# A change to a kernel

A Trainium2 kernel in raw Bass. Each change is traced through the code before it is run; then its result is given, and at the end why.

## The inputs

From the reference program:

~~~python
D_MODEL = 1024
BATCH = 1
SEQ = 256
DEPTH = 1
GRID_W = 64
CTX_LEN = 256
N_HEADS = 8
N_KV_HEADS = 2
HEAD_DIM = 128
ROPE_THETA = 10000.0
Q_BLOCK = 128
CONV_DIM = 512
CONV_WIDTH = 31
FFN_DIM = 2816
FFN_CONV_WIDTH = 3
EPS = 1e-6
Q_DIM = N_HEADS * HEAD_DIM
KV_DIM = N_KV_HEADS * HEAD_DIM
IN_DIM = Q_DIM + 2 * KV_DIM + 2 * CONV_DIM + 2 * D_MODEL
SPLITS = (Q_DIM, Q_DIM + KV_DIM, Q_DIM + 2 * KV_DIM, Q_DIM + 2 * KV_DIM + 2 * CONV_DIM)
CHUNK = 64
HEAD_DIM_2 = 64
H_SB = 8
H_CH = 8
W_SB = H_SB * HEAD_DIM_2
W_CH = H_CH * HEAD_DIM_2
MIX_WIDTH = W_SB + W_CH
LOOKBACK = 8
BAND = (LOOKBACK + 1) * CHUNK
REL_CLIP = 128
D_FF = 2816
PLE_DIM = 256
NEG_INF = -1e30
_drawn_inputs = setup_inputs
def setup_inputs(seed=0):
    out = dict(first_inputs(seed))
    for name, value in second_inputs(seed + 1).items():
        if name != "x":
            out[name + "_2"] = value
    return out
def setup_inputs(seed=0):
    import zlib
    import numpy as np
    out = dict(_drawn_inputs(seed))
    spreads = {}
    factors = {'ctx': 3.254,
     'norm1_g': 8.0,
     'q_norm_g': 8.0,
     'k_norm_g': 8.0,
     'conv_dw_b': 6.132,
     'conv_ln_g': 23.648,
     'conv_ln_b': 23.872,
     'norm2_g': 6.739,
     'ffn_dw_b': 8.0,
     'rel_bias_2': 7.431,
     'g_ffn2_pre_2': 2.803,
     'g_ffn2_post_2': 4.09,
     'g_ple_post_2': 3.073}
    for name, (base, spread) in spreads.items():
        noise = np.random.default_rng([zlib.crc32(name.encode()), seed]).standard_normal(out[name].shape)
        drawn = base * np.exp(spread * noise) if base else spread * noise
        out[name] = __import__('jax').numpy.asarray(drawn.astype(out[name].dtype))
    for name, factor in factors.items():
        out[name] = (out[name] * factor).astype(out[name].dtype)
    return out
~~~

## The kernel

This version passes the check below. Parts that the changes do not touch are left out, as marked.

~~~python
from contextlib import ExitStack
import numpy as np
import concourse.bass as bass
from concourse import mybir
P = 128
D = 1024
KD = D // P
T = 256
TT = T // P
HD = 128
NH = 8
NKV = 2
CD = 512
# ... lines 14 to 18 left out
F = 2816
KF = F // P
NPAIR = KF // 2
H2 = 8
HD2 = 64
W2 = H2 * HD2
EPS = 1e-6
CH = 2048
NR = 4
SC = 3 * P
GH = 4
# ... lines 30 to 38 left out
_n = 0
for _name, _rows in VROWS:
# ... lines 41 to 52 stand in the diff
        STAGES.append((f"pv{_h - 1}", 0, 1))
    _turn = []
    for _ in range(MOD_PER_HEAD[_h]):
        _block, _k = MOD_BLOCKS[1 + len(MOD_AT) // KD], len(MOD_AT) % KD
# ... lines 57 to 65 left out
STAGES += [("qa", 2, 2), ("ka", 2, 2), ("va", 2, 2), ("qb", 2, 2), ("stick0", 0, 1), ("kb", 2, 2),
# ... lines 67 to 74 stand in the diff
for _name, _nc, _na in STAGES:
    SPLIT[_name], ACC[_name] = _s, len(BANK)
# ... lines 77 to 83 left out
    for _ in range(_na):
        BANK.append(_free)
# ... lines 86 to 92 stand in the diff
USED = []
_u = 0
# ... lines 95 to 101 stand in the diff
            _u += 1
            USED.append(("chunk_used", _u))
        elif _name in TOKEN_STAGES:
# ... lines 105 to 111 left out
FREED = {}
def _freed(stage, sem, first):
# ... lines 114 to 121 stand in the diff
    FREED[ACC["u"] + _j] = ("conv_in", _j // 2 + 1)
# ... lines 123 to 126 left out
for _j in range(4):
# ... lines 128 to 131 left out
for _n in range(3):
    for _j in range(22):
        FREED[ACC[f"up{_n}"] + _j] = ("h_full", NPAIR * _n + _j // 2 + 1)
for _n, _name in enumerate(("down1", "wout2", "down2")):
    _freed(_name, "f_y", 4 * _n + 1)
for _n, _name in enumerate(("qa", "ka", "qb", "kb")):
# ... lines 138 to 140 left out
for _n in range(2):
    _freed(f"stick{_n}", "stick_o", _n + 1)
    _freed(f"band{_n}", "band_o", _n + 1)
# ... lines 144 to 151 stand in the diff
sc_ready nm_ready p_exp p_rec p_scaled pt_ps pt_done a_hi a_lo g_raw g_sig yb_done ya_done mg_full mg_hi mg_lo
# ... lines 153 to 157 left out
def build(nc, a):
    ctx = ExitStack()
    with ctx:
        def sb(name, shape, dt=F32, where=ctx):
            return where.enter_context(nc.sbuf_tensor(name, shape, dt))
        raw = [sb(f"raw{i}", [P, CH]) for i in range(NR)]
        whi = [sb(f"whi{i}", [P, CH], F32R) for i in range(NR)]
        wlo = [sb(f"wlo{i}", [P, CH], F32R) for i in range(NR)]
        X = sb("X", [P, TT, D])
        XN = sb("XN", [P, TT, D])
        FULL = sb("FULL", [P, KD, T])
        xhi = sb("x_hi", [P, KD, T], F32R)
        xlo = sb("x_lo", [P, KD, T], F32R)
        consts = sb("consts", [P, C_END])
        vt = sb("vt", [P, 3, P])
        sct = sb("sct", [P, KD, 32])
        modv = sb("modv", [P, 16, 2])
        mod2 = sb("mod2", [P, 32])
        gainA = sb("gainA", [P, 3, KD])
        small = sb("small", [P, 160])
        ss, ri = small[:, 0:2], small[:, 2:4]
        fss, fri = small[:, 4:6], small[:, 6:8]
        qss, qri = small[:, 8:40], small[:, 40:72]
# ... lines 181 to 183 left out
        minus_half = small[:, 136:137]
# ... lines 185 to 198 stand in the diff
        ph1.close()
# ... lines 200 to 207 left out
        qk2t = [sb(f"qk2_{n}", [P, H2 // 2, T], F32, ph3) for n in ("qa", "ka", "qb", "kb")]
# ... lines 209 to 211 left out
        ph3.close()
# ... lines 213 to 224 stand in the diff
        def accb(i):
            return acc[:, BANK[i], :]
        def half(buf, t):
            flat = buf[:, :, :].rearrange("p a b -> p (a b)")
# ... lines 229 to 276 stand in the diff
                kind.append(("mod_used", mods))
# ... lines 278 to 284 left out
        block = ctx.enter_context(nc.Block())
        @block.sync
        def _(sp):
            def slot_free(c):
# ... lines 289 to 311 stand in the diff
                    pair_load(q // 2, q)
                with sp.Fori(1, 5) as m:
                    for q in range(4):
                        sp.wait_ge(s["lo_done"], SPLIT[name] + 4 * m + q - NR + 1)
# ... lines 316 to 320 left out
        def _(pool):
            n_chain = [0]
            def chain(ins):
                n_chain[0] += 1
                ins.then_inc(s["pool_chain"], 1)
                pool.wait_ge(s["pool_chain"], n_chain[0])
# ... lines 327 to 330 left out
            chain(pool.memset(conv_x[:, :, T + PAD:T + 2 * PAD], 0.0))
# ... lines 332 to 338 stand in the diff
                for t in range(TT):
                    pool.tensor_tensor(rope[:, w, t * HD:(t + 1) * HD], g_,
                                       consts[:, C_COS + t * HD:C_COS + (t + 1) * HD], ALU.mult)
                    chain(pool.tensor_tensor(
                        rope[:, w + 1, t * HD:(t + 1) * HD].rearrange("p (i two) -> p i two", two=2), gsw,
                        consts[:, C_SIN + t * HD:C_SIN + (t + 1) * HD].rearrange("p (i two) -> p i two", two=2),
                        ALU.mult))
# ... lines 346 to 368 stand in the diff
                return v.rearrange("p (k n) -> p k n", n=1).broadcast_to([P, v.shape[1], T])
# ... lines 370 to 446 left out
        def _(pe):
            def chunk_ready(n):
                pe.wait_ge(s["lo_done"], n + 1)
# ... lines 450 to 454 left out
            def product(out, xh, xl, wh, wl, x_stationary, start, stop):
                if x_stationary:
                    pe.matmul(out, xh, wh, start=start, stop=False)
                    pe.matmul(out, xh, wl, start=False, stop=False)
                    return pe.matmul(out, xl, wh, start=False, stop=stop)
                pe.matmul(out, wh, xh, start=start, stop=False)
                pe.matmul(out, wh, xl, start=False, stop=False)
                return pe.matmul(out, wl, xh, start=False, stop=stop)
# ... lines 463 to 472 left out
            def tiles_stage(si, i, xh=xhi, xl=xlo, kt=KD, banks=1, n=None):
                chunk_ready(si)
                for b in range(banks):
# ... lines 476 to 482 stand in the diff
                        k_ready(c)
                def multiply(c, x, order):
                    w = [r[(si0 + c) % NR][:, :].rearrange("p (k n) -> p k n", k=kt) for r in (whi, wlo)]
                    xh, xl, t = stats[x]
                    for k, b in order:
# ... lines 488 to 490 left out
                        mm = product(accb(i0 + x * nb + b), xh[:, kk, t * P:(t + 1) * P],
                                     xl[:, kk, t * P:(t + 1) * P], w[0][:, k, b * 512:(b + 1) * 512],
                                     w[1][:, k, b * 512:(b + 1) * 512], True, kk == 0, kk == total - 1)
# ... lines 494 to 499 stand in the diff
                    ready(c)
                    for x in range(len(stats)):
                        mm = multiply(c, x, by_row)
# ... lines 503 to 508 stand in the diff
                    if x == 0:
                        ready(chunks - 1)
                    multiply(chunks - 1, x, by_bank)
            def mod_chunk(block, k, c):
                i = MOD_ACC[block]
                pe.wait_ge(landed[c % NR], 16 * (c // NR + 1))
                if k == 0:
                    bank_free(i)
                for b in range(MB):
                    mm = pe.matmul(acc[32 * b:32 * b + 32, MOD_BANK, :], sct[:, k, :],
# ... lines 519 to 525 stand in the diff
                mm.then_inc(s["mod_ps"], 1)
            def transpose_tokens(n, source, ready="xn_ready", first=None, tiles=range(KD)):
                for t in range(TT):
                    pe.wait_ge(s[ready], (TT * n if first is None else first) + t + 1)
                    for k in tiles:
                        mm = pe.transpose(tp[:, k // 2, (k % 2) * T + t * P:(k % 2) * T + (t + 1) * P],
                                          source[:, t, k * P:(k + 1) * P], ident)
# ... lines 533 to 547 stand in the diff
                if u >= 4:
                    pe.wait_ge(s["q_t"], u - 3)
# ... lines 550 to 565 stand in the diff
            for j in range(2, 4):
                rope_transposes(4 + j)
            def scores(h):
                for t in range(TT):
                    if h == 0:
                        pe.wait_ge(s["q_t"], 8)
# ... lines 572 to 639 left out
                tiles_stage(SPLIT["convout"] + j, ACC["convout"] + 2 * j, cvt_hi, cvt_lo, KC, 2)
# ... lines 641 to 645 left out
            token_stage(SPLIT["wout"], ACC["wout"], 4, 2, 2, x_tiles, KD,
                        lambda c: pe.wait_ge(s["mg_lo"], c + 1))
# ... lines 648 to 729 left out
            token_stage(SPLIT["va"], ACC["va"], 2, 4, 1, x_tiles, KD)
# ... lines 731 to 738 left out
            token_stage(SPLIT["vb"], ACC["vb"], 2, 4, 1, x_tiles, KD)
# ... lines 740 to 785 left out
            token_stage(SPLIT["wout2"], ACC["wout2"], 4, 2, 2, x_tiles, KD, mixer_ready)
# ... lines 787 to 801 left out
            token_stage(SPLIT["gate"], ACC["gate"], 4, 2, 2, x_tiles, KD, lambda c: x_ready(7, c))
        @block.scalar
        def _(act):
# ... lines 805 to 811 left out
            def splits_to(n):
                while n_split[0] < min(n, N_SPLIT):
                    si = n_split[0]
                    c = chunk_of[si]
                    split(si % NR, c % NR, 16 * (c // NR + 1), USED[si - NR] if si >= NR else None)
                    n_split[0] += 1
            def bank_ready(i):
                act.wait_ge(s["acc_ready"], i + 1)
            def x_hi(n, gain, shift, dst, banks=range(4)):
                for b in banks:
                    act.wait_ge(s["xt_ps"], 4 * n + b + 1)
                    if gain is None:
                        ins = act.copy(dst[:, 2 * b:2 * b + 2, :], tp[:, b, :].rearrange("p (k n) -> p k n", k=2))
                    else:
                        for k in (2 * b, 2 * b + 1):
# ... lines 827 to 860 stand in the diff
                    act.wait_ge(s["q_ss"], u)
                if v_tile is not None:
                    act.copy(V[:, v_tile, :], accb(i)[:, NKV * HD:2 * NKV * HD]).then_inc(s["v_done"], 1)
                for h in range(heads):
                    ins = act.activation(half(XN, 3)[:, h * HD:(h + 1) * HD], accb(i)[:, h * HD:(h + 1) * HD],
                                         ACT.Square, accum_out=qss[:, 4 * u + h:4 * u + h + 1])
                ins.then_inc(s["q_ss"], 1)
            def unit_out(u):
                act.wait_ge(s["q_tps"], u + 1)
                if u < 4:
                    b, t = u // 2, u % 2
                    dst = QT[:, 4 * b:4 * b + 4, t * P:(t + 1) * P]
                    ps = tp[:, u % 4, :].rearrange("p (h n) -> p h n", h=4)
                else:
                    t = (u - 4 + 2) % 4
# ... lines 876 to 893 stand in the diff
# ... lines 894 to 897 left out
            def pv_hi(h):
                bank_ready(ACC[f"pv{h}"])
                act.copy(side_hi[:, h, :], accb(ACC[f"pv{h}"])[:, 0:T]).then_inc(s["a_hi"], 1)
# ... lines 901 to 1103 left out
        def _(dve):
            n_split, n_chain, n_shift = [0], [0], [0]
            def chain(ins):
                n_chain[0] += 1
                ins.then_inc(s["dve_chain"], 1)
                dve.wait_ge(s["dve_chain"], n_chain[0])
# ... lines 1110 to 1114 left out
            def splits_to(n):
                while n_split[0] < min(n, N_SPLIT):
                    si = n_split[0]
                    split(si % NR, chunk_of[si] % NR, si + 1)
                    n_split[0] += 1
# ... lines 1120 to 1124 left out
            def scale_tokens(n, t, source):
                dve.wait_ge(s["ri_ready"], TT * n + t + 1)
                dve.tensor_scalar(XN[:, t, :], source[:, t, :], ri[:, t:t + 1], None, ALU.mult)\
                    .then_inc(s["xn_ready"], 1)
            def norm_tile(n, t, sem, value):
                dve.wait_ge(s[sem], value)
                mean_square(t, X, ss, "ss_ready")
# ... lines 1132 to 1138 stand in the diff
                        continue
                    dst = dl if shift is None else FULL
                    for k in (2 * b, 2 * b + 1):
                        ins = dve.scalar_tensor_tensor(dst[:, k, :], tp[:, b, (k % 2) * T:(k % 2 + 1) * T],
                                                       gain[:, k:k + 1], dh[:, k, :], ALU.mult, ALU.subtract)
                    if shift is not None:
                        ins.then_inc(s["shift_dve"], 1)
                        dve.wait_ge(s["shift_dve"], n_shift[0] + 1)
                        n_shift[0] += 1
                        for k in (2 * b, 2 * b + 1):
                            ins = dve.tensor_scalar(dl[:, k, :], FULL[:, k, :], shift(k), None, ALU.add)
                    ins.then_inc(s["xlo"], 1)
            dve.memset(sct[:, :, :], 0.0).then_inc(s["sct_zero"], 1)
            def mod_row(block):
                bank_ready(MOD_ACC[block])
# ... lines 1154 to 1182 stand in the diff
                def by_head(v):
# ... lines 1184 to 1188 left out
                dve.wait_ge(s["q_ri"], u + 1)
# ... lines 1190 to 1201 left out
                for h in range(heads):
                    ins = dve.tensor_tensor(
                        t2[:, h * HD:(h + 1) * HD].rearrange("p (i two) -> p i two", two=2),
                        qn[:, h * HD:(h + 1) * HD].rearrange("p (i two) -> p i two", two=2)[:, :, ::-1],
                        rope[:, kind_ + 1, t * HD:(t + 1) * HD].rearrange("p (i two) -> p i two", two=2), ALU.mult)
# ... lines 1207 to 1216 stand in the diff
                                  accb(ACC["u"] + 2 * j).rearrange("p (q n) -> p q n", q=2),
# ... lines 1218 to 1223 stand in the diff
            splits_to(SPLIT["g2"] + 2)
# ... lines 1225 to 1306 left out
            for j in range(4):
# ... lines 1308 to 1314 left out
                    .then_inc(s["mg_full"], 1)
# ... lines 1316 to 1322 stand in the diff
                for b in range(2):
                    i = ACC[name] + 2 * t + b
                    bank_ready(i)
                    dve.tensor_tensor(XN[:, t, b * 512:(b + 1) * 512], accb(i), bc[:, gate, b * 512:(b + 1) * 512],
                                      ALU.mult).then_inc(s["res_y"], 1)
                dve.wait_ge(s["res_y"], first + 2 * t + 2)
                dve.tensor_tensor(X[:, t, :], X[:, t, :], XN[:, t, :], ALU.add).then_inc(s[sem], 1)
# ... lines 1330 to 1523 left out
def constants():
# ... lines 1525 to 1539 left out
        k[:, C_SIN + t * HD:C_SIN + (t + 1) * HD] = sin
# ... lines 1541 to 1546 stand in the diff
            np.asarray(inputs["conv_dw_w"]).reshape(TAPS * KC, P),
# ... lines 1548 to 1550 left out
    for r, rows in enumerate(tall):
        out[:, r, 0:len(rows)] = rows.T
    return out
SHAPES = {"x": (T, D), "ctx": (T, D), "c": (D,), "c_ctx": (D,), "w_mod": (D, 6 * D), "b_mod": (6 * D,),
# ... lines 1555 to 1563 left out
def kernel(**inputs):
# ... lines 1565 to 1567 left out
    arrays = {name: np.ascontiguousarray(inputs[name]).reshape(shape) for name, shape in SHAPES.items()}
# ... lines 1569 to 1574 stand in the diff
    aps = {name: nc.dram_tensor(f"in_{name}", v.shape, mybir.dt.from_np(v.dtype), kind="ExternalInput").ap()
# ... lines 1576 to 1580 left out
~~~

## The check

Each version is built for the chip and then run in the instruction-level simulator with its race detector on. The run must end, and the outputs must be finite and agree with the reference within bounds. A version can fail by a data race, a semaphore race, a deadlock, NaN or inf, wrong values, a read of memory that it has not written, or a refusal by the build. The simulator fills memory that was never written with NaN and refuses most reads of bytes that still belong to an earlier tile. The race detector takes semaphore waits and drains, with what follows from them, as order. Queue order serves between TensorE's matmuls and transposes, except in the row-tile case below; on another engine it does not order a compute instruction's write after an earlier compute instruction's read, whatever the distance. It also counts as data races, when nothing orders them, two engines on one PSUM bank and 32-partition quadrant, reads included; two matmuls from different row tiles of one tiling mode into one bank and quadrant; and two Pool instructions in which different Q7 cores both read or both write the same 16 partitions, the cores being counted from each operand's start partition. A wait on an engine's compute instruction covers its earlier compute instructions. Most reads of SBUF or PSUM bytes last written under another tensor's name are refused, padding included.

## Change 1, to the kernel above

~~~diff
--- before.py
+++ after.py
@@ -41,12 +41,12 @@
     VAT[_name] = _n
     _n += _rows
 assert _n <= P
-C_ID, C_TRI, C_NEG, C_AVG, C_COS, C_SIN, C_SEL, C_END = 0, 128, 256, 384, 512, 768, 1024, 1032
+C_ID, C_SEL, C_SUM, C_FIRST, C_TRI, C_NEG, C_AVG, C_COS, C_SIN, C_END = 0, 128, 136, 138, 138, 266, 394, 522, 778, 1034
 MOD_BLOCKS = ("modA", "modB", "modC")
 MB, MW = 4, 512
 MOD_BANK = 3
 MOD_PER_HEAD = (1, 1, 2, 2, 2, 2, 3, 3)
-STAGES = [("modA", KD, 1), ("q", 4, 4), ("u", 4, 4), ("kv", 2, 4), ("g0", 1, 1), ("g1", 1, 1)]
+STAGES = [("q", 4, 4), ("u", 4, 4), ("kv", 2, 4), ("g0", 1, 1), ("g1", 1, 1)]
 MOD_AT = []
 for _h in range(NH):
     if _h:
@@ -67,8 +67,6 @@
            ("vb", 2, 2), ("stick1", 0, 1), ("band0", 0, 1), ("band1", 0, 1), ("wout2", 4, 4),
            ("up2", 22, 22), ("proj", 1, 0), ("down2", 11, 4), ("gate", 4, 4)]
 STREAM = [(_name, _j) for _name, _nc, _ in STAGES for _j in range(_nc)]
-STREAM.remove(("q", 0))
-STREAM.insert(STREAM.index(("modA", KD - 1)), ("q", 0))
 POS = {_chunk: _c for _c, _chunk in enumerate(STREAM)}
 SPLIT, ACC, BANK = {}, {}, []
 _s = _free = 0
@@ -86,7 +84,8 @@
         _free = (_free + 1) % _banks
 N_SPLIT = _s
 MOD_DONE = {_block: max(_h for _h, _b, _ in MOD_AT if _b == _block) for _block in MOD_BLOCKS[1:]}
-MOD_ACC = {"modA": ACC["modA"], "modB": ACC[f"modB.{KD - 1}"], "modC": ACC[f"modC.{KD - 1}"]}
+MOD_N = {"modB": KD + 1, "modC": KD + 2}
+MOD_ACC = {"modB": ACC[f"modB.{KD - 1}"], "modC": ACC[f"modC.{KD - 1}"]}
 def before_in_bank(i):
     return next((n for n in range(i - 1, -1, -1) if BANK[n] == BANK[i]), None)
 TOKEN_STAGES = ("q", "kv", "wout", "down0", "down1", "va", "vb", "wout2", "down2", "gate")
@@ -95,7 +94,7 @@
 for _name, _nc, _na in STAGES:
     if _name.startswith("mod"):
         continue
-    _runs = 2 if _name == "q" else 1
+    _runs = 1
     for _j in range(_nc):
         _per = _nc // _runs
         if _name == "proj":
@@ -114,8 +113,8 @@
     n = {st[0]: st[2] for st in STAGES}[stage]
     for j in range(n):
         FREED[ACC[stage] + j] = (sem, first + j)
-for _j, _name in enumerate(MOD_BLOCKS):
-    FREED[MOD_ACC[_name]] = ("mod_out", _j + 1)
+for _name in MOD_BLOCKS[1:]:
+    FREED[MOD_ACC[_name]] = ("mod_out", MOD_N[_name])
 _freed("q", "q_norm", 1)
 _freed("kv", "q_norm", 5)
 for _j in range(4):
@@ -144,8 +143,41 @@
 _freed("gate", "gate_s", 1)
 for _name in ("wout", "down0", "down1", "wout2", "down2", "gate"):
     assert BANK[ACC[_name]] % 2 == 0, _name
-SEMS = """hi_done lo_done mod_used mod_row mod_ps chunk_used acc_ready const_in vec_in x_in ctx_in p_in gain_in table_in
-sct_zero silu_c mod_out affine1 affine1c tables
+U0, G0 = NH * HD + 2 * NKV * HD, NH * HD + 2 * NKV * HD + 2 * CD
+def square(w, c0):
+    return (w, 0, 8, c0, 256)
+def deep(w, r, c0):
+    return (w, r, 4, c0, 512)
+def wide(w, r):
+    return (w, r, 2, 0, D)
+SOURCE = {"q": [wide("w_in", 2 * r) for r in range(4)],
+          "kv": [deep("w_in", 4 * r, NH * HD) for r in range(2)],
+          "u": [square("w_in", U0 + CD * h + 256 * j) for j in range(2) for h in range(2)],
+          "convout": [deep("w_conv_out", 0, 512 * j) for j in range(2)],
+          "wout": [wide("w_out", 2 * r) for r in range(4)],
+          "qa": [square("w_in_2", 256 * j) for j in range(2)],
+          "ka": [square("w_in_2", W2 + 256 * j) for j in range(2)],
+          "va": [deep("w_in_2", 4 * r, 2 * W2) for r in range(2)],
+          "qb": [square("w_in_2", 3 * W2 + 256 * j) for j in range(2)],
+          "kb": [square("w_in_2", 4 * W2 + 256 * j) for j in range(2)],
+          "vb": [deep("w_in_2", 4 * r, 5 * W2) for r in range(2)],
+          "wout2": [wide("w_out_2", 2 * r) for r in range(4)],
+          "proj": [wide("w_ple_proj_2", 0)],
+          "gate": [wide("w_ple_gate_2", 2 * r) for r in range(4)]}
+for _j in range(NH):
+    SOURCE[f"g{_j}"] = [square("w_in", G0 + 256 * _j)]
+for _b, _name in enumerate(MOD_BLOCKS[1:]):
+    for _k in range(KD):
+        SOURCE[f"{_name}.{_k}"] = [("w_mod", _k, 1, (_b + 1) * MB * MW, MB * MW)]
+for _j in range(4):
+    SOURCE[f"attnout{_j}"] = [square("w_attn_out", 256 * _j)]
+for _n, (_gate, _up) in enumerate(((("w_up", 0), ("w_up", F)), (("w_ffn1_gate_2", 0), ("w_ffn1_up_2", 0)),
+                                   (("w_ffn2_gate_2", 0), ("w_ffn2_up_2", 0)))):
+    SOURCE[f"up{_n}"] = [square(w, c0 + 256 * _j) for _j in range(NPAIR) for w, c0 in (_gate, _up)]
+for _n, _name in enumerate(("w_down", "w_ffn1_down_2", "w_ffn2_down_2")):
+    SOURCE[f"down{_n}"] = [wide(_name, 2 * r) for r in range(11)]
+SEMS = """hi_done lo_done mod_used mod_row mod_ps chunk_used acc_ready const_in rest_in vec_in x_in0 x_in1 ctx_in p_in gain_in table_in
+sct_zero silu_c moda_ps xt_in x0_hi x0_lo mod_out affine1 tables
 ss_ready ri_ready xn_ready xt_ps shift_dve xhi xlo
 q_ss v_done q_ri q_norm q_rot q_tps q_t
 glu_sig conv_in conv_out conv_dve ln_mean ln_c ln_sq ln_var ln_ve ln_r ln_diag ln_bc ln_n ln_y ln_hi ln_lo
@@ -185,14 +217,17 @@
         fss2 = small[:, 140:144]
         lnv = small[:, 138:140]
         modrow = sb("modrow", [P, MW])
+        ph0 = ExitStack()
+        early = [sb(f"early{i}", [P, CH], F32, ph0) for i in range(4)]
+        ph0.close()
         ph1 = ExitStack()
         QT = sb("QT", [P, NH, T], F32, ph1)
         KT = sb("KT", [P, NKV, 2 * T], F32, ph1)
         V = sb("V", [P, 4, NKV * HD], F32, ph1)
+        side_hi = sb("side_hi", [P, KD, T], F32R, ph1)
+        side_lo = sb("side_lo", [P, KD, T], F32R, ph1)
         G = sb("G", [P, 16, T], F32, ph1)
         conv_x = sb("conv_x", [P, KC, T + 2 * PAD], F32, ph1)
-        side_hi = sb("side_hi", [P, KD, T], F32R, ph1)
-        side_lo = sb("side_lo", [P, KD, T], F32R, ph1)
         cvt_hi = sb("cvt_hi", [P, KC, T], F32R, ph1)
         cvt_lo = sb("cvt_lo", [P, KC, T], F32R, ph1)
         rope = G[:, 8:13, :]
@@ -213,12 +248,15 @@
         acc = ctx.enter_context(nc.psum_tensor("acc", [P, NR, 512], F32))
         tp = ctx.enter_context(nc.psum_tensor("tp", [P, 4, 512], F32))
         s = {n: ctx.enter_context(nc.semaphore(n)) for n in SEMS}
+        early_in = [ctx.enter_context(nc.semaphore(f"early_in{i}")) for i in range(4)]
         landed = [ctx.enter_context(nc.semaphore(f"landed{i}")) for i in range(NR)]
         ident = consts[:, C_ID:C_ID + P]
         negtri = consts[:, C_TRI:C_TRI + P]
         negone = consts[:, C_NEG:C_NEG + P]
         avg = consts[:, C_AVG:C_AVG + P]
         pick = consts[:, C_SEL:C_SEL + 2 * MB]
+        pick_sum = consts[:, C_SUM:C_SUM + 2]
+        CTX = G[:, 0:8, :].rearrange("p (t k) n -> p t (k n)", t=TT)
         def vec(name, n, off=0):
             at = VAT[name] + off
             return vt[:, 0, at:at + n]
@@ -229,48 +267,12 @@
             return flat[:, t * 512:(t + 1) * 512]
         full2 = FULL[:, :, :].rearrange("p a b -> p (a b)")
         xn2 = XN[:, :, :].rearrange("p a b -> p (a b)")
-        def cols(w, k, c0, n):
-            return w[0:k * P, c0:c0 + n].rearrange("(k p) n -> p k n", p=P)
-        def rows(w, r, k):
-            return w[r * P:(r + k) * P, :].rearrange("(k p) n -> p k n", p=P)
-        def deep(w, r, c0):
-            return w[r * P:(r + 4) * P, c0:c0 + 512].rearrange("(k p) n -> p k n", p=P)
-        w_in, w_in2, w_mod = a["w_in"], a["w_in_2"], a["w_mod"]
-        QKV = NH * HD
-        U0, G0 = QKV + 2 * NKV * HD, QKV + 2 * NKV * HD + 2 * CD
-        src = {"modA": [w_mod[k * P:(k + 1) * P, 0:MB * MW].rearrange("(a p) n -> p a n", a=1) for k in range(KD)],
-               "q": [deep(w_in, 4 * r, 512 * b) for b in range(2) for r in range(2)],
-               "kv": [deep(w_in, 4 * r, QKV) for r in range(2)],
-               "u": [cols(w_in, 8, U0 + CD * h + 256 * j, 256) for j in range(2) for h in range(2)],
-               "convout": [cols(a["w_conv_out"], 4, 512 * j, 512) for j in range(2)],
-               "wout": [rows(a["w_out"], 2 * r, 2) for r in range(4)],
-               "qa": [cols(w_in2, 8, 256 * j, 256) for j in range(2)],
-               "ka": [cols(w_in2, 8, W2 + 256 * j, 256) for j in range(2)],
-               "va": [deep(w_in2, 4 * r, 2 * W2) for r in range(2)],
-               "qb": [cols(w_in2, 8, 3 * W2 + 256 * j, 256) for j in range(2)],
-               "kb": [cols(w_in2, 8, 4 * W2 + 256 * j, 256) for j in range(2)],
-               "vb": [deep(w_in2, 4 * r, 5 * W2) for r in range(2)],
-               "wout2": [rows(a["w_out_2"], 2 * r, 2) for r in range(4)],
-               "proj": [rows(a["w_ple_proj_2"], 0, 2)],
-               "gate": [rows(a["w_ple_gate_2"], 2 * r, 2) for r in range(4)]}
-        for j in range(NH):
-            src[f"g{j}"] = [cols(w_in, 8, G0 + 256 * j, 256)]
-        for b, block in enumerate(MOD_BLOCKS[1:]):
-            for k in range(KD):
-                first = (b + 1) * MB * MW
-                src[f"{block}.{k}"] = [w_mod[k * P:(k + 1) * P, first:first + MB * MW].rearrange("(a p) n -> p a n", a=1)]
-        for j in range(4):
-            src[f"attnout{j}"] = [cols(a["w_attn_out"], 8, 256 * j, 256)]
-        glu = [((a["w_up"], 0), (a["w_up"], F)), ((a["w_ffn1_gate_2"], 0), (a["w_ffn1_up_2"], 0)),
-               ((a["w_ffn2_gate_2"], 0), (a["w_ffn2_up_2"], 0))]
-        down = [a["w_down"], a["w_ffn1_down_2"], a["w_ffn2_down_2"]]
-        for n in range(3):
-            src[f"down{n}"] = [rows(down[n], 2 * r, min(2, KF - 2 * r)) for r in range(11)]
+        stream = a["stream"]
         kind = []
         mods = 0
         for name, j in STREAM:
             block, _, k = name.partition(".")
-            if block in MOD_BLOCKS and (int(k) if k else j) == KD - 1:
+            if block in MOD_BLOCKS and int(k) == KD - 1:
                 kind.append(("acc_ready", MOD_ACC[block] + 1))
             elif block in MOD_BLOCKS:
                 mods += 1
@@ -289,23 +291,42 @@
                 if c >= NR:
                     sem, value = kind[c - NR]
                     sp.wait_ge(s[sem], value)
+            def ring(c):
+                slot_free(c)
+                sp.dma_start(raw[c % NR][:, :], stream[c, :, :]).then_inc(landed[c % NR], 16)
+            def first_block(k):
+                if k >= 4:
+                    sp.wait_ge(s["moda_ps"], k - 3)
+                sp.dma_start(early[k % 4][:, :], a["early"][k, :, :]).then_inc(early_in[k % 4], 16)
             sp.dma_start(vt[:, :, :], a["vecs"]).then_inc(s["vec_in"], 16)
-            for name, j in STREAM:
+            for t in range(TT):
+                sp.dma_start(X[:, t, :], a["x"][t * P:(t + 1) * P, :]).then_inc(s[f"x_in{t}"], 16)
+            first_block(0)
+            ring(POS["q", 0])
+            first_block(1)
+            first_block(2)
+            ring(POS["q", 1])
+            first_block(3)
+            first_block(4)
+            ring(POS["q", 2])
+            first_block(5)
+            first_block(6)
+            ring(POS["q", 3])
+            first_block(7)
+            ring(POS["u", 0])
+            sp.dma_start(consts[:, C_FIRST:C_END], a["consts"][:, C_FIRST:C_END]).then_inc(s["rest_in"], 16)
+            ring(POS["u", 1])
+            sp.dma_start(CTX, a["ctx"].rearrange("(t p) d -> p t d", p=P)).then_inc(s["ctx_in"], 16)
+            for name, j in STREAM[POS["u", 2]:]:
                 c0 = POS[name, 0]
                 if not name.startswith("up"):
-                    c = POS[name, j]
-                    slot_free(c)
-                    w = src[name][j]
-                    sp.dma_start(raw[c % NR][:, :].rearrange("p (k n) -> p k n", k=w.shape[1]), w)\
-                        .then_inc(landed[c % NR], 16)
+                    ring(POS[name, j])
                     continue
                 if j:
                     continue
-                halves = glu[int(name[2:])]
                 def pair_load(j, q):
-                    w, first = halves[q % 2]
-                    sp.dma_start(raw[(c0 + q) % NR][:, :].rearrange("p (k n) -> p k n", k=8),
-                                 w[:, bass.ds(first + 256 * j, 256)].rearrange("(k p) n -> p k n", p=P))\
+                    sp.dma_start(raw[(c0 + q) % NR][:, :].rearrange("p (a n) -> p a n", a=1),
+                                 stream[bass.ds(c0 + 2 * j + q % 2, 1), :, :].rearrange("a p n -> p a n"))\
                         .then_inc(landed[(c0 + q) % NR], 16)
                 for q in range(4):
                     slot_free(c0 + q)
@@ -332,7 +353,21 @@
             pool.dma_start(rope[:, 4, 0:HD], bcast(a["k_norm_g"], HD)).then_inc(s["gain_in"], 16)
             pool.dma_start(rope[:, 4, HD:2 * HD], bcast(a["q_norm_g"], HD)).then_inc(s["gain_in"], 16)
             pool.wait_ge(s["gain_in"], 32)
-            pool.wait_ge(s["const_in"], 16)
+            def power(out, sem):
+                pool.tensor_tensor(out, out, minus_half.broadcast_to([P, out.shape[1]]), ALU.pow).then_inc(sem, 1)
+            def rsqrt(out, in_, width, sem):
+                chain(pool.tensor_scalar(out, in_, 1.0 / width, EPS, ALU.mult, ALU.add))
+                power(out, sem)
+            def rsqrt_norm(n):
+                for t in range(TT):
+                    pool.wait_ge(s["ss_ready"], TT * n + t + 1)
+                    rsqrt(ri[:, t:t + 1], ss[:, t:t + 1], 1, s["ri_ready"])
+            def rsqrt_unit(u):
+                pool.wait_ge(s["q_ss"], u + 1)
+                heads = 4 if u < 4 else NKV
+                rsqrt(qri[:, 4 * u:4 * u + heads], qss[:, 4 * u:4 * u + heads], HD, s["q_ri"])
+            rsqrt_norm(0)
+            pool.wait_ge(s["rest_in"], 16)
             for w, gat, factor in ((0, HD, float(HD) ** -0.5), (2, 0, 1.0)):
                 g_ = rope[:, 4, gat:gat + HD]
                 gsw = g_.rearrange("p (i two) -> p i two", two=2)[:, :, ::-1]
@@ -346,23 +381,15 @@
                 if factor != 1.0:
                     pool.tensor_scalar(rope[:, w:w + 2, :], rope[:, w:w + 2, :], factor, None, ALU.mult)\
                         .then_inc(s["tables"], 1)
-            def power(out, sem):
-                pool.tensor_tensor(out, out, minus_half.broadcast_to([P, out.shape[1]]), ALU.pow).then_inc(sem, 1)
-            def rsqrt(out, in_, width, sem):
-                chain(pool.tensor_scalar(out, in_, 1.0 / width, EPS, ALU.mult, ALU.add))
-                power(out, sem)
             def norm(n, tiles=(0, 1)):
                 for t in tiles:
                     pool.wait_ge(s["ss_ready"], TT * n + t + 1)
                     pool.tensor_tensor(ri[:, t:t + 1], ss[:, t:t + 1], minus_half, ALU.pow).then_inc(s["ri_ready"], 1)
-            for n in range(2):
-                for t in range(TT):
-                    pool.wait_ge(s["ss_ready"], TT * n + t + 1)
-                    rsqrt(ri[:, t:t + 1], ss[:, t:t + 1], 1, s["ri_ready"])
-            for u in range(8):
-                pool.wait_ge(s["q_ss"], u + 1)
-                heads = 4 if u < 4 else NKV
-                rsqrt(qri[:, 4 * u:4 * u + heads], qss[:, 4 * u:4 * u + heads], HD, s["q_ri"])
+            for u in range(4):
+                rsqrt_unit(u)
+            rsqrt_norm(1)
+            for u in range(4, 8):
+                rsqrt_unit(u)
             pool.wait_ge(s["conv_in"], 2)
             conv = XN[:, 1, :].rearrange("p (k n) -> p k n", k=KC)
             def per_channel(v):
@@ -476,7 +503,7 @@
                     bank_free(i + b)
                     mm = feature_tiles(si, i + b, xh, xl, kt, b, n)
                     mm.then_inc(s["acc_ready"], 1)
-            def token_stage(si0, i0, chunks, kt, nb, stats, total, k_ready=None):
+            def token_stage(si0, i0, chunks, kt, nb, stats, total, k_ready=None, x_wait=None):
                 def ready(c):
                     chunk_ready(si0 + c)
                     if k_ready is not None:
@@ -494,6 +521,9 @@
                         if kk == total - 1:
                             mm.then_inc(s["acc_ready"], 1)
                     return mm
+                def tile_ready(x):
+                    if x_wait is not None:
+                        x_wait(x)
                 by_row = [(k, b) for k in range(kt) for b in range(nb)]
                 by_bank = [(k, b) for b in range(nb) for k in range(kt)]
                 for c in range(chunks - 2):
@@ -503,6 +533,7 @@
                     mm.then_inc(s["chunk_used"], 1)
                 ready(chunks - 2)
                 for x in range(len(stats)):
+                    tile_ready(x)
                     mm = multiply(chunks - 2, x, by_row)
                     if x == len(stats) - 1:
                         mm.then_inc(s["chunk_used"], 1)
@@ -519,7 +550,7 @@
                                    raw[c % NR][:, b * MW:(b + 1) * MW], start=(k == 0), stop=(k == KD - 1))
                 mm.then_inc(s["mod_used" if k < KD - 1 else "acc_ready"], 1)
             def mod_turn(block):
-                pe.wait_ge(s["mod_row"], MOD_BLOCKS.index(block) + 1)
+                pe.wait_ge(s["mod_row"], MOD_N[block])
                 for q in range(4):
                     mm = pe.matmul(acc[:, MOD_BANK, 2 * MB * q:2 * MB * (q + 1)], modrow[:, q * P:(q + 1) * P], pick,
                                    start=True, stop=True)
@@ -533,15 +564,75 @@
                         if t == TT - 1 and k % 2:
                             mm.then_inc(s["xt_ps"], 1)
             def x_ready(n, b):
-                pe.wait_ge(s["xlo"], 4 * n + b + 1)
+                pe.wait_ge(s["xlo"], 4 * (n - 1) + b + 1)
             x_tiles = [(xhi, xlo, 0), (xhi, xlo, 1)]
+            def first_mod(k):
+                pe.wait_ge(early_in[k % 4], 16 * (k // 4 + 1))
+                if k >= 2:
+                    pe.wait_ge(s["mod_row"], k - 1)
+                for j in range(2):
+                    for b in range(MB):
+                        r = MB * j + b
+                        mm = pe.matmul(tp[32 * b:32 * b + 32, k % 2, 0:T], sct[:, r, :],
+                                       early[k % 4][:, r * T:(r + 1) * T], start=(j == 0), stop=(j == 1))
+                mm.then_inc(s["moda_ps"], 1)
+            def first_turn(k):
+                pe.wait_ge(s["mod_row"], k + 1)
+                for q in range(2):
+                    mm = pe.matmul(tp[:, 2, 4 * k + 2 * q:4 * k + 2 * q + 2],
+                                   modrow[:, (k % 2) * T + q * P:(k % 2) * T + (q + 1) * P], pick_sum,
+                                   start=True, stop=True)
+                mm.then_inc(s["mod_ps"], 1)
+            def x_transposes():
+                for t in range(TT):
+                    pe.wait_ge(s["xn_ready"], t + 1)
+                    for k in range(KD):
+                        mm = pe.transpose(acc[:, k // 2, (k % 2) * T + t * P:(k % 2) * T + (t + 1) * P],
+                                          XN[:, t, k * P:(k + 1) * P], ident)
+                        if t == TT - 1 and k % 2:
+                            mm.then_inc(s["xt_ps"], 1)
+            def q_tile(k):
+                chunk_ready(SPLIT["q"] + k // 2)
+                pe.wait_ge(s["x0_lo"], k + 1)
+                if k == 0:
+                    pe.wait_ge(s["xt_in"], 4)
+                w = [r[(SPLIT["q"] + k // 2) % NR][:, :].rearrange("p (k n) -> p k n", k=2) for r in (whi, wlo)]
+                for b in range(2):
+                    for t in range(TT):
+                        mm = product(accb(ACC["q"] + 2 * b + t), xhi[:, k, t * P:(t + 1) * P],
+                                     xlo[:, k, t * P:(t + 1) * P], w[0][:, k % 2, b * 512:(b + 1) * 512],
+                                     w[1][:, k % 2, b * 512:(b + 1) * 512], True, k == 0, k == KD - 1)
+                        if k == KD - 1:
+                            mm.then_inc(s["acc_ready"], 1)
+                if k % 2 and k < KD - 1:
+                    mm.then_inc(s["chunk_used"], 1)
             pe.wait_ge(s["const_in"], 16)
             pe.wait_ge(s["silu_c"], 1)
-            for k in range(KD):
-                if k == 4:
-                    transpose_tokens(0, XN)
-                mod_chunk("modA", k, POS["modA", k])
-            mod_turn("modA")
+            first_mod(0)
+            x_transposes()
+            first_turn(0)
+            first_mod(1)
+            first_turn(1)
+            q_tile(0)
+            first_mod(2)
+            q_tile(1)
+            first_turn(2)
+            first_mod(3)
+            first_turn(3)
+            first_mod(4)
+            q_tile(2)
+            first_turn(4)
+            q_tile(3)
+            first_mod(5)
+            first_turn(5)
+            first_mod(6)
+            q_tile(4)
+            first_turn(6)
+            first_mod(7)
+            q_tile(5)
+            first_turn(7)
+            q_tile(6)
+            q_tile(7)
             def rope_transposes(u):
                 heads = 4 if u < 4 else 2
                 pe.wait_ge(s["q_rot"], u + 1)
@@ -550,16 +641,14 @@
                 for h in range(heads):
                     mm = pe.transpose(tp[:, u % 4, h * P:(h + 1) * P], half(FULL, 2 * (u % 2))[:, h * P:(h + 1) * P], ident)
                 mm.then_inc(s["q_tps"], 1)
-            for b in range(2):
-                token_stage(SPLIT["q"] + 2 * b, ACC["q"] + 2 * b, 2, 4, 1, x_tiles, KD,
-                            (lambda c: (x_ready(0, 2 * c), x_ready(0, 2 * c + 1))) if b == 0 else None)
-                if b == 0:
-                    transpose_tokens(1, XN)
+            pe.wait_ge(s["rest_in"], 16)
             for j in range(4):
                 rope_transposes(j)
                 tiles_stage(SPLIT["u"] + j, ACC["u"] + j)
-            x_ready(1, 3)
-            token_stage(SPLIT["kv"], ACC["kv"], 2, 4, 1, x_tiles + [(side_hi, side_lo, 0), (side_hi, side_lo, 1)], KD)
+            pe.wait_ge(s["q_t"], 4)
+            transpose_tokens(1, CTX)
+            token_stage(SPLIT["kv"], ACC["kv"], 2, 4, 1, x_tiles + [(side_hi, side_lo, 0), (side_hi, side_lo, 1)], KD,
+                        x_wait=lambda x: x_ready(1, 3) if x == 2 else None)
             for j in range(2):
                 tiles_stage(SPLIT[f"g{j}"], ACC[f"g{j}"])
                 rope_transposes(4 + j)
@@ -827,34 +916,45 @@
                             ins = act.activation(dst[:, k, :], tp[:, b, (k % 2) * T:(k % 2 + 1) * T], ACT.Identity,
                                                  scale=gain[:, k:k + 1], bias=0.0 if shift is None else shift(k))
                     ins.then_inc(s["xhi"], 1)
-            act.dma_start(consts[:, :], a["consts"]).then_inc(s["const_in"], 16)
-            act.dma_start(X[:, :, :], a["x"].rearrange("(t p) d -> p t d", p=P)).then_inc(s["x_in"], 16)
-            CTX = G[:, 0:8, :].rearrange("p (t k) n -> p t (k n)", t=TT)
+            act.dma_start(consts[:, 0:C_FIRST], a["consts"][:, 0:C_FIRST]).then_inc(s["const_in"], 16)
             act.wait_ge(s["vec_in"], 16)
             act.wait_ge(s["sct_zero"], 1)
             act.activation(sct[:, :, 0], vec("c", 8), ACT.Silu)
             act.activation(sct[:, :, 1], vec("c_ctx", 8), ACT.Silu).then_inc(s["silu_c"], 1)
-            def norm(n, source):
-                for t in range(TT):
-                    act.activation(XN[:, t, :], source[:, t, :], ACT.Square, scale=float(D) ** -0.5,
+            for t in range(TT):
+                act.wait_ge(s[f"x_in{t}"], 16)
+                act.activation(XN[:, t, :], X[:, t, :], ACT.Square, scale=float(D) ** -0.5,
+                               accum_out=ss[:, t:t + 1]).then_inc(s["ss_ready"], 1)
+            for t in range(TT):
+                act.wait_ge(s["ri_ready"], t + 1)
+                act.activation(XN[:, t, :], X[:, t, :], ACT.Identity, scale=ri[:, t:t + 1]).then_inc(s["xn_ready"], 1)
+            def first_hi(k):
+                act.wait_ge(s["affine1"], k + 1)
+                act.activation(xhi[:, k, :], FULL[:, k, :], ACT.Identity, scale=gainA[:, 0, k:k + 1],
+                               bias=modv[:, k, 0:1]).then_inc(s["x0_hi"], 1)
+            act.wait_ge(s["xt_in"], 4)
+            first_hi(0)
+            splits_to(1)
+            first_hi(1)
+            first_hi(2)
+            splits_to(2)
+            first_hi(3)
+            first_hi(4)
+            splits_to(3)
+            first_hi(5)
+            first_hi(6)
+            splits_to(4)
+            first_hi(7)
+            splits_to(SPLIT["u"] + 1)
+            def context_norm():
+                act.wait_ge(s["ctx_in"], 16)
+                for t, junk in enumerate((cvt_hi, cvt_lo)):
+                    act.activation(junk[:, :, :].rearrange("p a b -> p (a b)"), CTX[:, t, :], ACT.Square, scale=float(D) ** -0.5,
                                    accum_out=ss[:, t:t + 1]).then_inc(s["ss_ready"], 1)
                 for t in range(TT):
-                    act.wait_ge(s["ri_ready"], TT * n + t + 1)
-                    act.activation(XN[:, t, :], source[:, t, :], ACT.Identity, scale=ri[:, t:t + 1])\
+                    act.wait_ge(s["ri_ready"], TT + t + 1)
+                    act.activation(CTX[:, t, :], CTX[:, t, :], ACT.Identity, scale=ri[:, t:t + 1])\
                         .then_inc(s["xn_ready"], 1)
-            act.wait_ge(s["x_in"], 16)
-            norm(0, X)
-            splits_to(1)
-            act.dma_start(CTX, a["ctx"].rearrange("(t p) d -> p t d", p=P)).then_inc(s["ctx_in"], 16)
-            act.wait_ge(s["affine1"], 1)
-            x_hi(0, gainA[:, 0, :], lambda k: modv[:, k, 0:1], xhi)
-            splits_to(2)
-            act.wait_ge(s["ctx_in"], 16)
-            act.wait_ge(s["xt_ps"], 4)
-            norm(1, CTX)
-            splits_to(4)
-            act.wait_ge(s["affine1c"], 1)
-            x_hi(1, gainA[:, 1, :], lambda k: modv[:, k, 1:2], side_hi)
             def unit_squares(u, i, heads, v_tile):
                 bank_ready(i)
                 if u:
@@ -876,18 +976,22 @@
                     dst = KT[:, :, t * P:(t + 1) * P]
                     ps = tp[:, u % 4, 0:NKV * P].rearrange("p (h n) -> p h n", h=NKV)
                 act.copy(dst, ps).then_inc(s["q_t"], 1)
-            splits_to(SPLIT["q"] + 4)
-            act.wait_ge(s["xt_ps"], 8)
             for u in range(4):
                 unit_squares(u, ACC["q"] + u, 4, None)
-                splits_to(SPLIT["u"] + u + 1)
+                splits_to(SPLIT["u"] + min(u + 2, 4))
             for j in range(2):
                 unit_out(2 * j)
                 unit_out(2 * j + 1)
+                if j == 1:
+                    splits_to(SPLIT["kv"] + 2)
                 bank_ready(ACC["u"] + 2 * j + 1)
                 act.activation(half(XN, j), accb(ACC["u"] + 2 * j + 1), ACT.Sigmoid)\
                     .then_inc(s["glu_sig"], 1)
-                splits_to(SPLIT["kv"] + j + 1)
+                if j == 0:
+                    splits_to(SPLIT["kv"] + 1)
+                    context_norm()
+            splits_to(SPLIT["g0"] + 1)
+            x_hi(1, gainA[:, 1, :], lambda k: modv[:, k, 1:2], side_hi)
             splits_to(SPLIT["g0"] + 2)
             for u in range(4, 8):
                 unit_squares(u, ACC["kv"] + u - 4, NKV, (u - 4 + 2) % 4)
@@ -1132,7 +1236,7 @@
                 scale_tokens(n, t, X)
             def x_lo(n, gain, shift, dh, dl, banks=range(4)):
                 for b in banks:
-                    dve.wait_ge(s["xhi"], 4 * n + b + 1)
+                    dve.wait_ge(s["xhi"], 4 * (n - 1) + b + 1)
                     if gain is None:
                         dve.tensor_tensor(dl[:, 2 * b:2 * b + 2, :], tp[:, b, :].rearrange("p (k n) -> p k n", k=2),
                                           dh[:, 2 * b:2 * b + 2, :], ALU.subtract).then_inc(s["xlo"], 1)
@@ -1154,29 +1258,68 @@
                 dve.tensor_copy(modrow[:, :], accb(MOD_ACC[block])).then_inc(s["mod_row"], 1)
             def mod_out(block):
                 n = MOD_BLOCKS.index(block)
-                dve.wait_ge(s["mod_ps"], n + 1)
+                dve.wait_ge(s["mod_ps"], MOD_N[block])
                 ps = acc[:, MOD_BANK, 0:8 * MB].rearrange("p (q b c) -> p b q c", q=4, b=MB)
                 bias = vec("b_mod", 16, 16 * n)
-                if n == 0:
-                    ins = dve.tensor_tensor(modv[:, :, :].rearrange("p (b q) c -> p b q c", b=MB),
-                                            bias.rearrange("p (b q c) -> p b q c", b=MB, c=1).broadcast_to([P, MB, 4, 2]),
-                                            ps, ALU.add)
-                else:
-                    ins = dve.tensor_tensor(mod2[:, 16 * (n - 1):16 * n].rearrange("p (b q) -> p b q", b=MB),
-                                            bias.rearrange("p (b q) -> p b q", b=MB), ps[:, :, :, 0], ALU.add)
-                ins.then_inc(s["mod_out"], 1)
-            mod_row("modA")
+                dve.tensor_tensor(mod2[:, 16 * (n - 1):16 * n].rearrange("p (b q) -> p b q", b=MB),
+                                  bias.rearrange("p (b q) -> p b q", b=MB), ps[:, :, :, 0], ALU.add)\
+                    .then_inc(s["mod_out"], 1)
+            def first_row(k):
+                dve.wait_ge(s["moda_ps"], k + 1)
+                dve.tensor_copy(modrow[:, (k % 2) * T:(k % 2 + 1) * T], tp[:, k % 2, 0:T]).then_inc(s["mod_row"], 1)
+            def first_out(k):
+                dve.wait_ge(s["mod_ps"], k + 1)
+                by_part = modv[:, :, :].rearrange("p (q k) c -> p q k c", q=2)
+                bias = vec("b_mod", 16).rearrange("p (q k c) -> p q k c", q=2, c=1)
+                dve.tensor_tensor(by_part[:, :, k, :], bias[:, :, k, :].broadcast_to([P, 2, 2]),
+                                  tp[:, 2, 4 * k:4 * k + 4].rearrange("p (q c) -> p q c", q=2), ALU.add)\
+                    .then_inc(s["mod_out"], 1)
+                dve.wait_ge(s["mod_out"], k + 1)
+                dve.scalar_tensor_tensor(gainA[:, 0:2, k], modv[:, 8 + k, :], 1.0,
+                                         vec("norm1_g", 1, k).broadcast_to([P, 2]), ALU.add, ALU.mult)\
+                    .then_inc(s["affine1"], 1)
+            def first_lo(k):
+                dve.wait_ge(s["x0_hi"], k + 1)
+                dve.wait_ge(s["affine1"], k + 1)
+                dve.scalar_tensor_tensor(FULL[:, k, :], FULL[:, k, :], gainA[:, 0, k:k + 1], xhi[:, k, :], ALU.mult,
+                                         ALU.subtract).then_inc(s["shift_dve"], 1)
+                n_shift[0] += 1
+                dve.wait_ge(s["shift_dve"], n_shift[0])
+                dve.tensor_scalar(xlo[:, k, :], FULL[:, k, :], modv[:, k, 0:1], None, ALU.add).then_inc(s["x0_lo"], 1)
+            first_row(0)
+            for b in range(4):
+                dve.wait_ge(s["xt_ps"], b + 1)
+                dve.tensor_copy(half(FULL, b), acc[:, b, :]).then_inc(s["xt_in"], 1)
             dve.wait_ge(s["vec_in"], 16)
-            mod_out("modA")
-            dve.wait_ge(s["mod_out"], 1)
-            for w, sem in ((0, "affine1"), (1, "affine1c")):
-                dve.scalar_tensor_tensor(gainA[:, w, :], modv[:, 8:16, w], 1.0, vec("norm1_g", 8), ALU.add, ALU.mult)\
-                    .then_inc(s[sem], 1)
-            dve.wait_ge(s["affine1"], 1)
+            dve.wait_ge(s["xt_in"], 4)
+            first_out(0)
+            first_lo(0)
             splits_to(1)
-            x_lo(0, gainA[:, 0, :], lambda k: modv[:, k, 0:1], xhi, xlo)
+            first_row(1)
+            first_out(1)
+            first_lo(1)
+            first_row(2)
+            first_out(2)
+            first_lo(2)
+            splits_to(2)
+            first_row(3)
+            first_out(3)
+            first_lo(3)
+            first_row(4)
+            first_out(4)
+            first_lo(4)
+            splits_to(3)
+            first_row(5)
+            first_out(5)
+            first_lo(5)
+            first_row(6)
+            first_out(6)
+            first_lo(6)
+            first_row(7)
             splits_to(4)
-            x_lo(1, gainA[:, 1, :], lambda k: modv[:, k, 1:2], side_hi, side_lo)
+            first_out(7)
+            first_lo(7)
+            splits_to(SPLIT["u"] + 1)
             def unit(u, i, heads, t, kind_):
                 w = heads * HD
                 qn, t1, t2 = (half(FULL, x)[:, 0:w] for x in (1, 2 * (u % 2), 3))
@@ -1207,10 +1350,9 @@
                 chain(ins)
                 dve.tensor_tensor(t1, t1, t2, ALU.add).then_inc(s["q_rot"], 1)
             dve.wait_ge(s["tables"], 1)
-            splits_to(SPLIT["q"] + 4)
             for u in range(4):
                 unit(u, ACC["q"] + u, 4, u % 2, 0)
-                splits_to(SPLIT["u"] + u + 1)
+                splits_to(SPLIT["u"] + min(u + 2, 4))
             for j in range(2):
                 dve.wait_ge(s["glu_sig"], j + 1)
                 dve.tensor_tensor(conv_x[:, 2 * j:2 * j + 2, PAD:PAD + T],
@@ -1218,6 +1360,8 @@
                                   half(XN, j).rearrange("p (q n) -> p q n", q=2), ALU.mult)\
                     .then_inc(s["conv_in"], 1)
                 splits_to(SPLIT["kv"] + j + 1)
+            splits_to(SPLIT["g0"] + 1)
+            x_lo(1, gainA[:, 1, :], lambda k: modv[:, k, 1:2], side_hi, side_lo)
             splits_to(SPLIT["g0"] + 2)
             for u in range(4, 8):
                 unit(u, ACC["kv"] + u - 4, NKV, u % 2, 2 if u < 6 else None)
@@ -1316,7 +1460,7 @@
                 dve.wait_ge(s["mg_hi"], j + 1)
                 dve.tensor_tensor(xlo[:, 2 * j:2 * j + 2, :], FULL[:, 2 * j:2 * j + 2, :], xhi[:, 2 * j:2 * j + 2, :],
                                   ALU.subtract).then_inc(s["mg_lo"], 1)
-            dve.wait_ge(s["mod_out"], 3)
+            dve.wait_ge(s["mod_out"], MOD_N["modC"])
             chain(dve.scalar_tensor_tensor(gainA[:, 2, :], mod2[:, 16:24], 1.0, vec("norm2_g", 8), ALU.add, ALU.mult))
             splits_to(SPLIT["wout"] + 4)
             def residual(name, t, gate, first, sem):
@@ -1541,6 +1685,7 @@
     for b in range(MB):
         for c in range(2):
             k[32 * b + c, C_SEL + 2 * b + c] = 1.0
+            k[32 * b + c, C_SUM + c] = 1.0
     return k
 def vectors(inputs):
     tall = [np.concatenate([np.asarray(inputs[name]).reshape(-1, P) for name, _ in VROWS]),
@@ -1569,6 +1714,15 @@
     rel = np.ascontiguousarray(inputs["rel_bias_2"])[0]
     arrays["bias"] = np.pad(rel[:, 1:], ((0, 0), (0, 2 * T - 2 * P + P - 1)), mode="edge")
     arrays["consts"] = constants()
+    stream = np.empty((len(STREAM), P, CH), np.float32)
+    for c, (name, j) in enumerate(STREAM):
+        w, r, k, c0, n = SOURCE[name][j]
+        stream[c] = arrays[w][r * P:(r + k) * P, c0:c0 + n].reshape(k, P, n).transpose(1, 0, 2).reshape(P, CH)
+    first = arrays["w_mod"][:, 0:2 * D].reshape(KD, P, 2, KD, P).transpose(3, 1, 0, 2, 4)
+    arrays["early"] = np.ascontiguousarray(first).reshape(KD, P, CH)
+    for w in sorted({SOURCE[name][j][0] for name, j in STREAM}):
+        del arrays[w]
+    arrays["stream"] = stream
     arrays["vecs"] = vectors(arrays)
     for name in [n for n, _ in VROWS] + ["conv_dw_w", "ffn_dw_w", "ffn_dw_b"]:
         del arrays[name]
~~~

### Trace

1. The hunks, in order.
- Constants: reordered, with C_SUM added, C_FIRST=138 and C_END=1034.
- Stages: modA leaves STAGES and STREAM. MOD_N is {9, 10}, and `_runs` is 1 for q.
- Host: SOURCE, `stream` and `early` are packed on the host.
- Semaphores: rest_in, x_in0/1, moda_ps, xt_in, x0_hi, x0_lo and early_in[4] are new.
- SBUF: ph0 holds early0..3, and side_hi/side_lo move ahead of G.
- SP: new load order.
- Pool: rsqrt_norm(0) runs before the tables, rsqrt_norm(1) between units 3 and 4.
- PE: first_mod, first_turn, x_transposes, q_tile; the context is transposed after u.
- ACT and DVE: matching first_* functions, context_norm in place in CTX, and xhi/xlo counts rebased by n-1.

2. Overlay. Each early buffer is 2048*4 = 8192 B, so ph0 is 32768 B. In ph1, QT is 8192, KT 4096, V 4096, side_hi 8192 and side_lo 8192, together 32768. G (with rope and CTX) and conv_x therefore begin past early3, so Pool's early memsets and gain DMAs do not touch it. QT's first write is `act.copy(dst, ps)` after q_tps 1. PE raises that after first_mod(7), by which time it has waited on every early_in. side_hi and side_lo are written after xt_ps 5, later still. The overlay is ordered.

3. Packing. early is reshaped to (r, p, part, kk, n) and transposed to (kk, p, r, part, n), so `early[k%4][:, r*T:(r+1)*T]` holds 128 shift and 128 scale columns for input block r. first_mod sums r=b and r=4+b into quadrant b. pick_sum has ones at 32b+c, so it sums the quadrants. Rows with c>=2 are zero from the sct memset, and M=32 writes them all. Output columns 4k+2q+c match "(q c)", and modv index q*8+k matches its shift and scale uses. Every SOURCE entry has k*n = 2048: wide 2*1024, deep 4*512, square 8*256, mod 1*2048. down reaches rows 20..21 of 22, and proj takes 256 rows. For the up stages, row c0+2j+q%2 with j=2m+q//2 is c0+4m+q. Weights are deleted only after both packings.

4. Do the early buffers recycle safely? first_block(4) waits moda_ps 1, first_block(5) 2, first_block(6) 3, first_block(7) 4, each being first_mod(k-4). PE waits early_in at 16, then 32; the second DMA on a semaphore is issued only after PE passed the first wait. No semaphore race.

5. Does SP's order deadlock with PE? first_block(6) needs first_mod(2), behind q_tile(0), which needs chunk 0 and early0..2, all loaded. first_block(7) needs first_mod(3), behind q_tile(1): chunk 0 and early3, loaded. q_tile(4) and q_tile(5) need chunk 2, issued before first_block(5). q_tile(6) needs chunk 3, issued before first_block(7). ring(u0) at c=4 waits only for raw slot 0, released after its split.

6. DVE, ACT and PE on the first trips. moda_ps 1 gives first_row(0), mod_row 1. PE runs its transposes, DVE copies four banks (xt_in 4), and first_turn(0) gives mod_ps 1. first_out(0) gives affine1 1, first_hi(0) gives x0_hi 1, first_lo(0) gives x0_lo 1. splits_to(1) follows on both, then q_tile(0). Middle trip, k=4: first_mod(4) waits mod_row 3, first_turn(4) waits mod_row 5, and DVE's first_row(4) needs moda_ps 5. Last trip: first_row(7) precedes splits_to(4) and first_out(7); ACT's fourth split comes after first_hi(6), which DVE has already served with affine1 7. No cycle.

7. PSUM banks in tp. first_mod(k) writes bank k%2 after mod_row k-1, so first_row(k-2) has read it. first_turn(k+1) writes bank 2 after mod_row k+2, and first_row(k+1) follows first_out(k) on DVE, so that wait covers the read. The column tiles of first_mod share a bank but sit in different quadrants. The Trainium skill's PSUM page says first_mm clears bits and not data, so two starts in bank 2 leave both results readable.

8. modrow halves. first_row(k) waits for first_mod(k), and PE issued first_turn(k-2) before it: turn0 before mod2, turn1 before mod3, turn2 before mod4, turn3 before mod5, turn4 before mod6, turn5 before mod7. Ordered.

9. The acc banks. Transposes fill bank k//2, DVE reads bank b after xt_ps b+1, and q_tile(0) waits xt_in 4. q_tile needs four distinct banks; the lines assigning `_banks` are left out, but wout in the old code also kept four open accumulators. q_tile raises chunk_used at k=1,3,5, three times, as a four-chunk token_stage does, and acc_ready in order 2b+t.

10. Same-engine hazards. first_lo overwrites FULL[:, k] after x0_hi k+1, then waits shift_dve before writing xlo. ACT's Identity into XN follows its Square through ss_ready, Pool and ri_ready. Likewise context_norm writes CTX in place only after ri_ready 3 or 4. The VectorE page warns that the DRAIN after every DVE op does not protect a read after write; mod_out, affine1 and xt_in are waited before modv, gainA and FULL are read. unit(0) rewrites FULL only after q_ri 1, which descends from x0_lo 8.

11. Context path. PE waits q_t 4 before overwriting tp. xn_ready 3 and 4 come from context_norm, which needs Pool's rsqrt_norm(1); Pool reaches it after q_ss 4, raised before ACT's j loop. ACT then passes q_tps 3 and 4, splits kv1 and g0, and runs x_hi(1). DVE's x_lo(1) waits xhi 1..4. PE waits xlo 4 at x==2, before the kv tiles that read side_hi and side_lo. g0's split (si=10, slot 2) waits on u2, already done. unit(4) writes half 1 of FULL after x_lo(1)'s last shift_dve wait, which covers DVE's earlier reads of it, and waits q_norm 5 before it writes half 3. The junk output in cvt_hi/cvt_lo is 4*256 = 1024 wide and rewritten before use.

12. Constants. ident, pick and pick_sum lie in columns 0..137 under const_in. Pool waits rest_in before cos/sin, and PE waits rest_in before later stages. X is loaded by x_in0/1, and DVE's later reads descend from ACT's waits.

13. Counts. mod_row, mod_ps and mod_out reach 8, then 9 and 10, matching MOD_N; the printed modC wait now uses MOD_N. Any other absolute waits on mod_out, xhi or xlo, and the ph2/ph3 tensors over the shifted G, are in lines left out.

14. Weighing. No printed line yields a fault. The riskiest new access is the reuse of tp bank 2 and modrow across eight pipelined blocks: tp bank 2 is closed by `pe.wait_ge(s["mod_row"], k + 1)` with first_out(k) ahead of first_row(k+1), modrow by the order in step 8. The remaining risk is in unprinted counts. The forecast is that the version will pass.

Verdict before the run: it passes the check (chance of passing: 80 in 100).

### Result

The version passed the check. It also gave the right result on a Trainium2 chip.

## Why change 1 passed

A near version failed with a semaphore race:

~~~text
SemaphoreRace: Activation (I-5955) waits for semaphore $110 x_in >= 16, which can be met by SP (I-53) (incremented it to 16) and also by SP (I-54) (incremented it to 32): on hardware the wait may pass after either.
~~~

From that version to this one:

~~~diff
--- before.py
+++ after.py
@@ -177,5 +177,5 @@
 for _n, _name in enumerate(("w_down", "w_ffn1_down_2", "w_ffn2_down_2")):
     SOURCE[f"down{_n}"] = [wide(_name, 2 * r) for r in range(11)]
-SEMS = """hi_done lo_done mod_used mod_row mod_ps chunk_used acc_ready const_in rest_in vec_in x_in ctx_in p_in gain_in table_in
+SEMS = """hi_done lo_done mod_used mod_row mod_ps chunk_used acc_ready const_in rest_in vec_in x_in0 x_in1 ctx_in p_in gain_in table_in
 sct_zero silu_c moda_ps xt_in x0_hi x0_lo mod_out affine1 tables
 ss_ready ri_ready xn_ready xt_ps shift_dve xhi xlo
@@ -301,5 +301,5 @@
             sp.dma_start(vt[:, :, :], a["vecs"]).then_inc(s["vec_in"], 16)
             for t in range(TT):
-                sp.dma_start(X[:, t, :], a["x"][t * P:(t + 1) * P, :]).then_inc(s["x_in"], 16)
+                sp.dma_start(X[:, t, :], a["x"][t * P:(t + 1) * P, :]).then_inc(s[f"x_in{t}"], 16)
             first_block(0)
             ring(POS["q", 0])
@@ -923,5 +923,5 @@
             act.activation(sct[:, :, 1], vec("c_ctx", 8), ACT.Silu).then_inc(s["silu_c"], 1)
             for t in range(TT):
-                act.wait_ge(s["x_in"], 16 * (t + 1))
+                act.wait_ge(s[f"x_in{t}"], 16)
                 act.activation(XN[:, t, :], X[:, t, :], ACT.Square, scale=float(D) ** -0.5,
                                accum_out=ss[:, t:t + 1]).then_inc(s["ss_ready"], 1)
@@ -949,7 +949,6 @@
             def context_norm():
                 act.wait_ge(s["ctx_in"], 16)
-                junk = cvt_hi[:, :, :].rearrange("p a b -> p (a b)")
-                for t in range(TT):
-                    act.activation(junk, CTX[:, t, :], ACT.Square, scale=float(D) ** -0.5,
+                for t, junk in enumerate((cvt_hi, cvt_lo)):
+                    act.activation(junk[:, :, :].rearrange("p a b -> p (a b)"), CTX[:, t, :], ACT.Square, scale=float(D) ** -0.5,
                                    accum_out=ss[:, t:t + 1]).then_inc(s["ss_ready"], 1)
                 for t in range(TT):
~~~

The easiest place to break was the load of X, which change 1 moves to SP as two DMAs, one per token tile. The first `ACT.Square` reads `X[:, 0, :]` while the second DMA may still be in flight. The line that keeps it right is `.then_inc(s[f"x_in{t}"], 16)`, paired with `act.wait_ge(s[f"x_in{t}"], 16)`: each semaphore has one DMA, so 16 can mean only that tile.

The near version put both loads on `x_in` and waited for `16 * (t + 1)`. Its message says `x_in >= 16` can be met by SP I-53 and also by SP I-54: nothing orders the two increments. The Trainium skill's DMA page gives the chip's side: a DMA's count of 16 is built from engines that finish independently, so two DMAs in flight on one semaphore can reach a value before the first has landed. The near version was not run on the chip. The last hunk of the repair, which gives the two context Squares separate junk buffers, touches neither the semaphore nor the wait in the message; whether it was needed is not shown.

The reused `early_in` semaphores escape this because `first_block(k)` for k >= 4 waits `moda_ps` k - 3. `first_mod(k - 4)` raises that value only after its own wait on the same semaphore, so the next DMA is issued after that wait has passed. Reuse of the tp banks holds through `first_mod`'s wait for `mod_row` k - 1, `first_turn`'s for k + 1, and the DVE order of `first_out(k)` before `first_row(k+1)`. Reuse of the `modrow` halves holds because PE issues `first_turn(k-2)` before `first_mod(k)`, and `first_row(k)` waits for `moda_ps` k + 1.

The trace in hindsight. Steps 4 to 8 carried the forecast: the recycling of `early_in`, the PE order and the bank waits recount correctly. The gap is in step 12, which says only "X is loaded by x_in0/1" and never asks why there are two semaphores, although the near version failed exactly there. Step 4 did apply the right test, to `early_in` alone.

Step 9 (`_banks`), the `up` row count in step 3, the later rewriting of the junk output in step 11 and the remaining counts in step 13 rested on left-out lines. The passing run settles those doubts for the checker, and the correct chip result shows no harm there in that run.

To carry over. When one load is split into several DMAs, check for every wait whether another DMA that increments the same semaphore can be in flight; if so, each needs its own semaphore, or the wait must take the total of their increments, as Pool's wait for `gain_in` 32 does, or the other's increment must be ordered after the earlier wait or after the increments which that wait counts.
